# A change to a kernel

A Trainium2 kernel in raw Bass. Each change is traced through the code before it is run; then its result is given, and at the end why.

## The inputs

From the reference program:

~~~python
D_MODEL = 1024
BATCH = 1
SEQ = 256
DEPTH = 2
GRID_W = 64
HEAD_DIM = 64
N_HEADS_TOTAL = D_MODEL // HEAD_DIM
GROUP_HEADS = N_HEADS_TOTAL // 4
GROUP_KV_HEADS = GROUP_HEADS // 2
GQA_GROUP = GROUP_HEADS // GROUP_KV_HEADS
MIX_WIDTH = 4 * GROUP_HEADS * HEAD_DIM
ROPE_THETA = 10000.0
NORM_EPS = 1e-6
Q_BLOCK = 128
NEG_INF = -1e30
NA_WIN_ROWS = 8
NA_WIN_COLS = 16
MLA_Q_RANK = D_MODEL // 4
MLA_KV_RANK = D_MODEL // 8
MLA_NOPE = HEAD_DIM
MLA_ROPE = HEAD_DIM // 2
MLA_V = HEAD_DIM
SW_WINDOW = 128
D_FF = 2816
CONV_W = 3
SPLIT_SIZES = (
    GROUP_HEADS * HEAD_DIM, GROUP_HEADS * HEAD_DIM, GROUP_HEADS * HEAD_DIM,
    MLA_Q_RANK, MLA_KV_RANK, MLA_ROPE,
    GROUP_HEADS * HEAD_DIM, GROUP_KV_HEADS * HEAD_DIM, GROUP_KV_HEADS * HEAD_DIM,
    GROUP_HEADS * HEAD_DIM, GROUP_KV_HEADS * HEAD_DIM, GROUP_KV_HEADS * HEAD_DIM,
)
IN_COLS = sum(SPLIT_SIZES)
HEAD_DIM_2 = D_MODEL // 16
SB_HEADS = 6
ML_HEADS = 6
SG_GROUPS = 4
IN_WIDTH = sum(IN_SIZES)
def setup_inputs(seed=0):
    out = dict(first_inputs(seed))
    for name, value in second_inputs(seed + 1).items():
        if name != "x":
            out[name + "_2"] = value
    return out
def setup_inputs(seed=0):
    import zlib
    import numpy as np
    out = dict(_drawn_inputs(seed))
    spreads = {}
    factors = {'mla_q_gain': 2.866,
     'ax_q_gain': 3.139,
     'ax_k_gain': 3.065,
     'sw_sink': 8.0,
     'conv_b': 4.167,
     'norm1_g_2': 4.338,
     'sb_qn_g_2': 8.0,
     'sb_kn_g_2': 8.0,
     'ml_conv_b_2': 8.0,
     'ml_i_b_2': 64.0,
     'sg_vn_g_2': 8.0,
     'sg_b_2': 8.0,
     'out_g_2': 5.346,
     'norm2_g_2': 8.0}
    for name, (base, spread) in spreads.items():
        noise = np.random.default_rng([zlib.crc32(name.encode()), seed]).standard_normal(out[name].shape)
        drawn = base * np.exp(spread * noise) if base else spread * noise
        out[name] = jnp.asarray(drawn.astype(out[name].dtype))
    for name, factor in factors.items():
        out[name] = (out[name] * factor).astype(out[name].dtype)
    return out
~~~

## The kernel

This version passes the check below. Parts that the changes do not touch are left out, as marked.

~~~python
from collections import namedtuple
from contextlib import ExitStack
import numpy as np
import concourse.bass as bass
from concourse import mybir
F32 = mybir.dt.float32
F32R = mybir.dt.float32r
BF16 = mybir.dt.bfloat16
U32 = mybir.dt.uint32
ALU = mybir.AluOpType
ACT = mybir.ActivationFunctionType
AX = mybir.AxisListType.X
P = 128
T = 256
NT = T // P
D = 1024
KD = D // P
L = 2
HD = 64
# ... lines 20 to 28 left out
NF = FF // P
# ... lines 30 to 34 left out
PH = 8
TOPK = 16
NKEY = 128
# ... lines 38 to 48 left out
def build(nc, a, out, dbg=None, blocks=(1, 2)):
    with ExitStack() as ctx:
# ... lines 51 to 57 left out
        ARENA_N = 45824
        HT_AT = ARENA_N
        arena_bytes = -(-nc.sbuf_base // 32) * 32
        ARENA = sb("ARENA", [P, ARENA_N + 2 * KD * T])
        part_tensors = {}
        bank = [ctx.enter_context(nc.psum_tensor(f"bank{i}", [P, 512], F32)) for i in range(8)]
        SLOTS = 12
        PIECES, PIECE_N = 8, 2 * 512
        w_loaded = [nc.alloc_semaphore(f"w_loaded{q}") for q in range(PIECES)]
        row_loaded = [nc.alloc_semaphore(f"row_loaded{s}") for s in range(SLOTS)]
        semaphores = {}
        numbers_used = set()
        def S(name):
            if name not in semaphores:
                semaphores[name] = nc.alloc_semaphore(name, row_loaded[-1].num + 1 + len(semaphores))
                numbers_used.add(semaphores[name].num)
            return semaphores[name]
# ... lines 75 to 78 left out
        def view(ap, *dims, off=0):
            return bass.AP(ap.tensor, ap.offset + off, [list(ap.ap[0])] + [list(d) for d in dims])
# ... lines 81 to 87 left out
        ident = const("ident")
        def arena(at, n, parts=P):
            assert at + n <= ARENA_N + 2 * KD * T, (at, n)
            return ARENA[0:parts, at:at + n]
        def shaped(at, *shape):
            n = int(np.prod(shape))
            ap = arena(at, n)
            strides = [int(np.prod(shape[i + 1:])) for i in range(len(shape))]
            return view(ap, *zip(strides, shape))
# ... lines 97 to 104 left out
        def mm3(out_ap, w_hi, w_lo, x_hi, x_lo, start, stop):
            mm = nc.tensor.matmul
# ... lines 107 to 133 left out
        def post_norm(turn, done, out_bank, gain, gain_sem, mg, junk):
# ... lines 135 to 137 left out
            def act(act):
                act.wait_ge(*done)
                for t in range(NT):
                    for n in range(2):
                        if n == 1:
                            act.wait_ge(S(tag + "_scaled"), before + 2 * t + 1)
                        nc.scalar.activation(junk[:, 2 * t + n, :], out_bank[t][n][:, :], ACT.Square, scale=D ** -0.5,
                                             accum_out=ss[:, 2 * t + n:2 * t + n + 1]).then_inc(S(tag + "_squares"), 1)
# ... lines 146 to 153 left out
            def dve(dve):
                dve.wait_ge(*done)
# ... lines 156 to 164 left out
                for t in range(NT):
                    dve.wait_ge(S(tag + "_rstd"), before_x + t + 1)
                    nc.vector.scalar_tensor_tensor(X[:, t, :], mg[:, t, :], rstd[:, t:t + 1], X[:, t, :],
                                                   ALU.mult, ALU.add).then_inc(S(tag + "_x"), 1)
# ... lines 169 to 175 left out
        def pre_norm(tag, x_ready, l, which, xn, banks_read=None, first=4, turn=0, late=False):
# ... lines 177 to 180 left out
            def act_squares(act):
                for t in range(NT):
                    if x_ready:
                        act.wait_ge(*x_ready(t))
                    nc.scalar.activation(xn[:, t, :], X[:, t, :], ACT.Square, scale=D ** -0.5,
                                         accum_out=ss[:, t:t + 1]).then_inc(S(tag + "_squares"), 1)
# ... lines 187 to 202 left out
            def dve_low(dve, k0=0, k1=KD):
                for k in range(k0, k1):
                    dve.wait_ge(S(tag + "_hi"), before_k + k + 1)
                    nc.vector.scalar_tensor_tensor(HT_LO[:, k, :], bank[(k + first) % 8][:, 0:T], gain(k), HT_HI[:, k, :],
                                                   ALU.mult, ALU.subtract).then_inc(S(tag + "_lo"), 1)
# ... lines 208 to 228 left out
        def ring_linear(tag, w_view, raw_at, unit_at, chunks, ring):
            n_units = KD * len(chunks)
            def unit(n):
# ... lines 232 to 245 left out
            def high(act, n):
# ... lines 247 to 251 left out
                nc.scalar.copy(unit(n)[0], raw(n)).then_inc(S(tag + "_hi"), 1)
            def low(dve, n):
                dve.wait_ge(S(tag + "_hi"), n + 1)
                nc.vector.tensor_tensor(unit(n)[1], raw(n), unit(n)[0], ALU.subtract).then_inc(S(tag + "_lo"), 1)
# ... lines 256 to 272 left out
        def gated_ffn(tag, l, at, x_low):
# ... lines 274 to 298 left out
            def sp_down_early(sp):
                for s in range(2):
                    load_down(sp, s, s)
                sp.dma_start(arena(conv_at, NF * 8), a["conv_params"][l, :, :]).then_inc(s_("conv_loaded"), 16)
            def sp_rest(sp):
                with sp.Fori(1, NF // 2) as it:
                    for s in range(2):
                        j = it * 2 + s
                        sp.wait_ge(s_("up_lo"), it * 8 + 4 * (s - 1))
                        load_up(sp, j, s)
                        sp.wait_ge(s_("down_lo"), it * 4 + 2 * (s - 1))
                        load_down(sp, j, s)
            def pe_early(pe):
                pe.sem_inc(s_("up_used"), 2)
                pe.sem_inc(s_("down_used"), 2)
            def pe(pe):
                def up(s, j, first=False):
                    pe.wait_ge(s_("ubank_free"), j)
                    for u in range(4):
                        pe.wait_ge(s_("up_lo"), j * 4 + (u - 3))
                        side, half = u // 2, u % 2
# ... lines 320 to 352 left out
            def act_split_up(act, s, j, turn):
                act.wait_ge(s_(f"up_loaded{s}"), turn)
                act.wait_ge(s_("up_used"), j)
                for u in range(4):
                    nc.scalar.copy(up_hi[s][u], up_raw[s][:, u, :]).then_inc(s_("up_hi"), 1)
            def act_split_down(act, s, j, turn):
                act.wait_ge(s_(f"down_loaded{s}"), turn)
                act.wait_ge(s_("down_used"), j)
                for n in range(2):
                    nc.scalar.copy(down_hi[s][n], down_raw[s][:, n, :]).then_inc(s_("down_hi"), 1)
            def act_early(act):
                act.sem_inc(s_("ubank_free"), 2)
# ... lines 365 to 367 left out
            def act(act, fill):
# ... lines 369 to 378 left out
                def gelu(s, j):
                    act.wait_ge(s_("conv_ready"), j)
                    nc.scalar.activation(ge[s], cc[s][:, 0, :], ACT.Gelu_apprx_tanh).then_inc(s_("gelu_ready"), 1)
# ... lines 382 to 410 left out
            def dve_split_down(dve, s, j):
                for n in range(2):
                    dve.wait_ge(s_("down_hi"), j * 2 + (n - 1))
                    nc.vector.tensor_tensor(down_lo[s][n], down_raw[s][:, n, :], down_hi[s][n],
                                            ALU.subtract).then_inc(s_("down_lo"), 1)
# ... lines 416 to 456 left out
            return stage(sp_up_early=sp_up_early, sp_down_early=sp_down_early, sp_rest=sp_rest, pe_early=pe_early, pe=pe, act_early=act_early, act=act,
                         dve_early=dve_early, dve=dve, out_bank=[[bank[2 * t + n] for n in range(2)] for t in range(NT)],
                         done=(s_("down_used"), NF + 2))
# ... lines 460 to 471 left out
        def first_layers():
# ... lines 473 to 501 left out
            xn = shaped(post_gain_at + 2 * D, NT, D)
# ... lines 503 to 527 left out
            def mixing(l):
# ... lines 529 to 598 left out
                def act(act):
# ... lines 600 to 608 left out
                    def lat_squares():
                        act.drain()
                        for t in range(NT):
                            nc.scalar.activation(junk, z[:, t, B_CQ:B_CQ + 256], ACT.Square, accum_out=ssB[:, t:t + 1])
                            act.drain()
                            last = nc.scalar.activation(junk[:, 0:128], z[:, t, B_CKV:B_CKV + 128], ACT.Square,
                                                        accum_out=ssB[:, 2 + t:3 + t])
# ... lines 616 to 641 left out
                    def exps(h):
# ... lines 643 to 698 left out
                def dve(dve):
# ... lines 700 to 751 left out
                    def scaled(h):
# ... lines 753 to 755 left out
                        if masked[h]:
# ... lines 757 to 760 left out
                            add = bias[:, i, :, :] if kind == "na" else const("mask_sw", (T, NT), (1, T))
# ... lines 762 to 771 left out
                    def normalised(h):
# ... lines 773 to 777 left out
                        nc.vector.reciprocal(sums[:, h, :], sums[:, h, :]).then_inc(s_("att_recip"), 1)
# ... lines 779 to 781 left out
                    def low_part(pair):
                        dve.wait_ge(s_("att_hi"), pair + 1)
                        nc.vector.tensor_tensor(HT_LO[:, pair, :], bank[4 + pair % 2][:, 0:T], HT_HI[:, pair, :],
                                                ALU.subtract).then_inc(s_("att_lo"), 1)
# ... lines 786 to 825 left out
                def pe(pe):
# ... lines 827 to 859 left out
                    def scores(h):
# ... lines 861 to 875 left out
                    def turn(h):
# ... lines 877 to 1064 left out
            return ring
        def second_layers(ring):
# ... lines 1067 to 1073 stand in the diff
            heads_at = region(HEADS_AT, *[6 * T] * 4, NT * 384, NT * NH6 * 65, T, 4)
            sb_hi, sb_lo, ml_hi, ml_lo = [view(parts(at, 6 * T), (T, 6), (1, T)) for at in heads_at[0:4]]
            sbv = shaped(heads_at[4], NT, 384)
            vaug = shaped(heads_at[5], NT, NH6, 65)
            m_row, m_rows = ARENA[0:NH6, heads_at[6]:heads_at[6] + T], arena(heads_at[6], T)
            sgb = arena(heads_at[7], 4)
            z_at, qkc_at, qkm_at, sq_at, svg_at, conv_at, ifb_at = region(WQ_AT, NT * Z2, 6 * T, 6 * T, NT * 768, 256, 32, 2)
# ... lines 1081 to 1085 left out
            xn = shaped(XN_AT, NT, D)
# ... lines 1087 to 1116 left out
            def mixing_in(l, ring):
# ... lines 1118 to 1130 left out
                def unit(n):
# ... lines 1132 to 1139 left out
                def high(act, n):
# ... lines 1141 to 1145 left out
                    nc.scalar.copy(unit(n)[0], raw(n)).then_inc(S("in2_hi"), 1)
                def low(dve, n):
                    dve.wait_ge(S("in2_hi"), n + 1)
                    nc.vector.tensor_tensor(unit(n)[1], raw(n), unit(n)[0], ALU.subtract).then_inc(S("in2_lo"), 1)
# ... lines 1150 to 1188 left out
                def sb_high(act, g):
                    act.wait_ge(S("sb_turned"), 6)
                    nc.scalar.copy(sb_hi[:, g, :], bank[4 + g % 3][:, g // 3 * T:(g // 3 + 1) * T]).then_inc(S("sb_high"), 1)
                def sb_low(dve, g):
                    dve.wait_ge(S("sb_high"), 6)
                    nc.vector.tensor_tensor(sb_lo[:, g, :], bank[4 + g % 3][:, g // 3 * T:(g // 3 + 1) * T], sb_hi[:, g, :],
                                            ALU.subtract).then_inc(S("sb_low"), 1)
                def act(act, attend):
                    for n in range(UNITS, n_units):
# ... lines 1198 to 1223 left out
                        if (c, k) == (8, 7):
                            act.wait_ge(S("m_ready"), 1)
                            nc.scalar.activation(row(6), row(6), ACT.Exp, scale=-1.0).then_inc(S("em_ready"), 1)
# ... lines 1227 to 1233 left out
                        if (c, k) == (9, 7):
                            act.wait_ge(S("ml_silu"), 1)
                            nc.scalar.copy(ml_hi, qkm).then_inc(S("ml_high"), 1)
# ... lines 1237 to 1242 left out
                def dve(dve, attend):
# ... lines 1244 to 1256 left out
                    for n in range(UNITS, n_units):
# ... lines 1258 to 1306 left out
                        if (c, k) == (8, 5):
                            dve.drain()
                            tt(row(6), row(4), row(5), ALU.add).then_inc(S("m_ready"), 1)
# ... lines 1310 to 1338 left out
                    tt(ml_lo, qkm, ml_hi, ALU.subtract).then_inc(S("ml_low"), 1)
# ... lines 1340 to 1422 left out
            NPICK = PH * TOPK
            units = [(t, h) for t in range(NT) for h in range(PH)]
# ... lines 1425 to 1431 stand in the diff
            groups = [(0, (0, 2, 4)), (0, (1, 3, 5)), (1, (0, 2)), (1, (1, 3)), (1, (4, 5))]
            N_GROUPS = len(groups)
# ... lines 1434 to 1445 left out
            row_banks = [(bank[0], bank[1]), (bank[2], bank[3])]
# ... lines 1447 to 1450 left out
            HT = [shaped(HT_AT + t * 2 * D, KD, P) for t in range(NT)]
            wq_at = [WQ_AT + h % 4 * 2 * D for h in range(PH)]
            wq_at[4:6] = [UNIT_AT + s * 2 * D for s in (2, 3)]
            gain_row = arena(HT_AT + D, D)
            keysT = shaped(KEYS_AT, PH, 2, NKEY)
            gate_at, picked_at, dots_at, gelu_at, diag_at = region(GATES_AT, T, T, T, T, 4 * P)
            gate = shaped(gate_at, NT, NPICK)
            picked = shaped(picked_at, NT, NPICK).bitcast(U32)
            dots = shaped(dots_at, NT, NPICK)
# ... lines 1460 to 1465 stand in the diff
                pair = lambda at: shaped(at, 2, TOPK)
                return stage(rest=shaped(rest, 2, NKEY), sv=pair(sv), siu=pair(siu).bitcast(U32), si=pair(si),
                             best=arena(best, T), rest2=arena(rest2, T), bv=arena(bv, TOPK), bpu=arena(bpu, TOPK).bitcast(U32),
                             ku=pair(ku).bitcast(U32), kf=pair(kf), idx=pair(idx), number=arena(number, TOPK),
                             eq=shaped(eq_at, 2, TOPK, TOPK))
            choices = [choice(XN_AT + D, HT_AT + 7 * 512), choice(WORK_AT, WORK_AT + 1008)]
            Q_AT = WORK_AT + 1792
            q_ring = [shaped(Q_AT + i * 2 * T, 2, NT, P) for i in range(2)]
            sc = [shaped(Q_AT + 4 * T + (h + PH - 1) % PH * 4 * NKEY, 2, NT, NKEY) for h in range(PH)]
# ... lines 1475 to 1480 stand in the diff
            step_after_row = {1: 2, 17: 3, 21: 4, 25: 5, 29: 6, 33: 7, 49: 8, 65: 9, 81: 10}
            ADD_ROW, SUM_ROW, NORM_ROW, TURN_ROW, TAKE_ROW = 4, 6, 9, 9, 13
            def mixing_out(l, ring, next_loads):
# ... lines 1484 to 1512 left out
                mm = nc.tensor.matmul
# ... lines 1514 to 1524 left out
                def softplus(dve, j):
                    dve.wait_ge(S("sb_log"), j + 1)
                    nc.vector.scalar_tensor_tensor(lg[j], zs[j], 0.0, lg[j], ALU.max, ALU.add).then_inc(S("sb_softplus"), 1)
                def sb_arg(dve, j):
# ... lines 1529 to 1531 left out
                    nc.vector.tensor_tensor(blocks(zs[j], j), sums, blocks(zs[j], j), ALU.subtract).then_inc(S("sb_arg"), 1)
# ... lines 1533 to 1543 left out
                def sb_weight(act, j):
                    act.wait_ge(S("sb_arg"), j + 1)
                    nc.scalar.activation(lg[j], zs[j], ACT.Exp, scale=-1.0).then_inc(S("sb_weight"), 1)
                def score(to, j, i, kb, hi, lo, part):
                    t, heads = groups[j]
                    h = heads[i]
                    side = slice((h % 2) * HD, (h % 2 + 1) * HD)
# ... lines 1551 to 1553 left out
                def two_scores(to, j, hi, lo, done):
# ... lines 1555 to 1560 left out
                    even.then_inc(S(done), 1)
                    odd.then_inc(S(done), 1)
                def last_scores(pe, to, hi, lo, done):
                    for i in range(2):
# ... lines 1565 to 1567 left out
                        if i == 0:
                            last.then_inc(S(done + "_even"), 1)
                            pe.wait_ge(S(done + "_even"), 1)
                    last.then_inc(S(done), 1)
# ... lines 1572 to 1657 left out
                def loads_a_layer(i):
                    return 16 * slot_of.count(slot_of[i])
                def sp(sp):
# ... lines 1661 to 1666 left out
                    sp.dma_start(gain_row, a["norm2_g_2"][l:l + 1, :].broadcast_to([P, D])
                                 ).then_inc(S("x_gain_loaded"), 16)
                    sp.dma_start(arena(KEYS_AT, NSET * NKEY), a["keys_t"][l, :, :]).then_inc(S("keys_loaded"), 16)
                    sp.dma_start(base, a["layer_base"][l, :, :]).then_inc(S("base_loaded"), 16)
                    load_wq(sp, 1)
                    for h in range(2, 6):
                        load_wq(sp, h)
                    for h in range(6, PH):
# ... lines 1675 to 1683 stand in the diff
                        pool.wait_ge(S("x_sums"), t + 1)
# ... lines 1685 to 1691 stand in the diff
                        if i == 6:
                            pool.wait_ge(S("out2_done"), 2 * NT - 1)
                        if i == 8:
                            pool.wait_ge(S("out2_done"), 2 * NT)
                        if i == 0:
                            pool.wait_ge(S("picked_ready"), 1)
                        elif i == 8:
                            pool.wait_ge(S("picked_ready"), 2)
                        elif i % TOPK == 0:
                            pool.wait_ge(S("picked_ready"), i // TOPK + 2)
                        if row_before[i] is None:
                            if i >= FEW:
                                pool.wait_ge(S("q_filled"), len(steps))
                        else:
                            pool.wait_ge(S("row_used"), row_before[i] + 1)
# ... lines 1707 to 1715 stand in the diff
                        for i, h in enumerate(heads):
                            for kb in range(t + 1):
                                last = mm(to[:, h * n:(h + 1) * n], block(w, j, i, kb), v(kb, h), start=(kb == 0),
# ... lines 1719 to 1765 left out
                    def queries(s):
# ... lines 1767 to 1774 left out
                        for side in range(2):
                            w = shaped(wq_at[h] + side * D, KD, P)
                            for k in range(KD):
                                if len(ts) == NT:
                                    to, x = q_bank[:, side * T:(side + 1) * T], view(HT[0][:, k, :], (2 * D, NT), (1, P))
                                    to = view(to, (P, NT), (1, P))
                                else:
                                    at = side * T + ts[0] * P
                                    to, x = q_bank[:, at:at + P], HT[ts[0]][:, k, :]
                                last = mm(to, w[:, k, :], x, start=(k == 0), stop=(k == KD - 1), skip_group_check=True)
                        last.then_inc(S("q_filled"), 1)
                    def key_scores(s):
# ... lines 1787 to 1789 left out
                        if s >= 1:
                            pe.wait_ge(S("sc_taken"), s)
                        for side in range(2):
                            for t in ts:
                                last = mm(key_bank[:, (2 * side + t) * P:(2 * side + t + 1) * P], q_ring[s % 2][:, side, t, :],
                                          keysT[:, h, side, :], start=True, stop=True, skip_group_check=True)
                        last.then_inc(S("sc_filled"), 1)
                    def add_row(i):
                        t, c = rows[i]
# ... lines 1799 to 1808 stand in the diff
                    ml_values(0)
                    ml_values(1)
# ... lines 1811 to 1833 left out
                    turn_y(1)
                    out(1, 0)
# ... lines 1836 to 1845 stand in the diff
                                rows_in_a_loop(i0, count)
                        if i in inside:
# ... lines 1848 to 1855 left out
                def act(act):
# ... lines 1857 to 1876 left out
                    def x_squares(t):
                        for c in range(2):
                            act.wait_ge(S("x_added"), 2 * t + c + 1)
                            cols = slice(c * 512, (c + 1) * 512)
                            nc.scalar.activation(xn[:, t, cols], X[:, t, cols], ACT.Square, scale=D ** -0.5,
                                                 accum_out=xss[:, 2 * t + c:2 * t + c + 1]).then_inc(S("x_squares"), 1)
# ... lines 1883 to 1895 left out
                    def take_scores(s):
# ... lines 1897 to 1902 left out
                        last.then_inc(S("sc_taken"), 1)
                    def gate_exp(u):
                        t, h = units[u]
                        g = gate[:, t, h * TOPK:(h + 1) * TOPK]
                        act.wait_ge(S("gate_arg"), u + 1)
                        nc.scalar.activation(g, g, ACT.Exp, accum_out=gate_sum[:, u:u + 1]).then_inc(S("gate_exp"), 1)
                    def gelu(i):
                        t, c = rows[i]
                        act.wait_ge(S("dots_ready"), i + 1)
# ... lines 1912 to 1933 left out
                    y_root(1)
                    take_queries(1)
# ... lines 1936 to 1942 stand in the diff
                        if i == ADD_ROW:
                            x_squares(1)
# ... lines 1945 to 1948 left out
                        if i - 7 in step_after_row:
                            take_scores(step_after_row[i - 7])
# ... lines 1951 to 1956 stand in the diff
                    def ml_probs(j):
                        dve.wait_ge(S("ml_weight"), j + 1)
                        dve.wait_ge(S("ml_scores"), j + 1)
                        stt(mlw[j], used(ml_bank[j], j), HD ** -0.5, mlw[j], ALU.mult, ALU.mult).then_inc(S("ml_probs"), 1)
                    def y_sums(t):
# ... lines 1962 to 1975 left out
                        v.tensor_scalar(ss, ss, 1.0 / HD, EPS, ALU.mult, ALU.add).then_inc(S("y_sums"), 1)
# ... lines 1977 to 1993 left out
                    def add_mixed(t):
                        for c in range(2):
                            dve.wait_ge(S("out2_done"), 2 * t + c + 1)
                            xx = X[:, t, c * 512:(c + 1) * 512]
                            tt(xx, xx, out_banks[t][c][:, :], ALU.add).then_inc(S("x_added"), 1)
                    def x_sum(t):
                        dve.wait_ge(S("x_squares"), 2 * t + 2)
                        v.tensor_scalar(xss[:, 2 * t:2 * t + 1], xss[:, 2 * t:2 * t + 1], xss[:, 2 * t + 1:2 * t + 2], EPS,
                                        ALU.add, ALU.add).then_inc(S("x_sums"), 1)
                    def normed(t):
# ... lines 2004 to 2006 left out
                        stt(xn[:, t, :], X[:, t, :], x_rstd[:, t:t + 1], gain_row, ALU.mult, ALU.mult
                            ).then_inc(S("x_xn"), 1)
                    def take_x(t):
                        dve.wait_ge(S("x_turned"), 2 * t + 2)
                        tt(HT[t][:, 4:8, :], view(out_banks[t][1][:, :], (P, 4), (1, P)),
# ... lines 2012 to 2025 stand in the diff
                        dve.drain()
                        for side in range(2):
                            v.max_index(w.siu[:, side, 8:16], w.sv[:, side, 8:16], w.rest[:, side, :])
                        v.tensor_tensor(view(w.best, (16, 16), (1, 16)), view(w.sv[:, 0, 0:1], (1, 16), (0, 16)),
# ... lines 2030 to 2036 stand in the diff
                        v.max_index(w.bpu[:, 0:8], w.bv[:, 0:8], w.best)
# ... lines 2038 to 2057 stand in the diff
                        dve.drain()
                        v.tensor_scalar(ku[:, 0, :], bpu, 4, None, ALU.logical_shift_right)
                        v.tensor_scalar(ku[:, 1, :], bpu, 15, None, ALU.bitwise_and)
# ... lines 2061 to 2063 left out
                        v.tensor_tensor(eq, view(w.kf[:, 0, c0:c0 + 1], (TOPK, 2), (1, n), (0, TOPK)),
                                        const("iota", (0, 2), (0, n), (1, TOPK)), ALU.is_equal)
                        dve.drain()
                        v.tensor_tensor(eq, eq, view(w.si, (TOPK, 2), (0, n), (1, TOPK)), ALU.mult)
                        dve.drain()
                        v.reduce_sum(idx, eq, AX)
                        dve.drain()
# ... lines 2071 to 2078 stand in the diff
                        dve.wait_ge(S("gate_exp"), u + 1)
                        v.reciprocal(gate_sum[:, u:u + 1], gate_sum[:, u:u + 1])
                        dve.drain()
                        v.tensor_scalar(g, g, gate_sum[:, u:u + 1], None, ALU.mult)
                        dve.drain()
                    def row_dots(i):
                        t, c = rows[i]
                        u = slot[slot_of[i]][:, 0:D]
                        dve.wait_ge(row_loaded[slot_of[i]], l * loads_a_layer(i) + 16 * (in_slot[i] + 1))
                        v.tensor_tensor_reduce(u, u, xn[:, t, :], 1.0, 0.0, ALU.mult, ALU.add, dots[:, t, c:c + 1]
                                               ).then_inc(S("dots_ready"), 1)
                    def diagonal(i):
                        t, c = rows[i]
                        if i % TOPK == 0:
                            normalise(i // TOPK)
                        dve.wait_ge(S("gelu_ready"), i + 1)
                        if i >= N_DIAG:
# ... lines 2096 to 2103 stand in the diff
                    ml_probs(0)
                    ml_probs(1)
# ... lines 2106 to 2127 left out
                    y_sums(1)
                    y_scaled(1)
# ... lines 2130 to 2136 stand in the diff
                            numbers(1)
                        row_dots(i)
                        if i >= 1:
                            diagonal(i - 1)
# ... lines 2141 to 2148 left out
                        u = i // TOPK + AHEAD
                        if i % TOPK == 11 and u < len(units):
                            first_choice(u)
                        if i % TOPK == 15 and u < len(units):
# ... lines 2153 to 2161 stand in the diff
                             suffix_sums=suffix_sums, ml_rows=ml_rows, ml_scores=ml_scores, gates=gates, gated=gated,
                             ml_weight=ml_weight)
            for l in range(L):
# ... lines 2165 to 2169 left out
                pre = pre_norm("pre2", None, l, 2, xn, first=0, late=True)
# ... lines 2171 to 2238 left out
    before = p[:, None] < p
# ... lines 2240 to 2255 left out
def lay_out(i):
# ... lines 2257 to 2277 left out
    rows = np.stack([window[:, :, 7 - q:11 - q] for q in range(4)], axis=2)
# ... lines 2279 to 2299 left out
def kernel(**inputs):
# ... lines 2301 to 2303 left out
    arrays, args = {}, {}
    for name, v in lay_out(inputs).items():
        arrays[f"in_{name}"] = v
        args[name] = nc.dram_tensor(f"in_{name}", v.shape, mybir.dt.from_np(v.dtype), kind="ExternalInput").ap()
# ... lines 2308 to 2311 left out
~~~

## The check

Each version is built for the chip and then run in the instruction-level simulator with its race detector on. The run must end, and the outputs must be finite and agree with the reference within bounds. A version can fail by a data race, a semaphore race, a deadlock, NaN or inf, wrong values, a read of memory that it has not written, or a refusal by the build. The simulator fills memory that was never written with NaN and refuses most reads of bytes that still belong to an earlier tile.

## Change 1, to the kernel above

~~~diff
--- before.py
+++ after.py
@@ -1067,7 +1067,9 @@
             HEADS_AT, WQ_AT, XN_AT, KEYS_AT, GATES_AT, WORK_AT = 16384, 24576, 32768, 34816, 36864, 38688
             SLOTS_AT = ([UNIT_AT + s * 2 * D for s in (0, 1)] + [HEADS_AT + s * 2 * D for s in range(4)]
                         + [RING_AT + s * 2 * D for s in range(4)] + [UNIT_AT + s * 2 * D for s in (2, 3)])
+            SLOTS_AT += [WQ_AT + s * 2 * D for s in range(4)]
             slot = [arena(at, 2 * D) for at in SLOTS_AT]
+            late_home = [12, 13, 14, 15, 6, 7, 8, 9, 10, 11, 0, 1, 2, 3, 4, 5]
             def region(at, *sizes):
                 starts = [at + sum(sizes[:i]) for i in range(len(sizes))]
                 return starts
@@ -1425,7 +1427,9 @@
             rows = [(t, h * TOPK + k) for t, h in units for k in range(TOPK)]
             AHEAD = 2
             FEW, N_FEW = 10, 110
-            slot_of = [i % FEW if i < N_FEW else (i - N_FEW) % SLOTS for i in range(len(rows))]
+            LATE = NPICK
+            slot_of = [i % FEW if i < N_FEW else (i - N_FEW) % SLOTS if i < LATE else late_home[i % TOPK]
+                       for i in range(len(rows))]
             in_slot = [slot_of[:i].count(slot_of[i]) for i in range(len(rows))]
             row_before = [max([j for j in range(i) if slot_of[j] == slot_of[i]], default=None) for i in range(len(rows))]
             table = a["uv_rows"]
@@ -1460,6 +1464,10 @@
             gelu_dots = shaped(gelu_at, NT, NPICK)
             N_DIAG = 4
             diag = [arena(diag_at + i * P, P) for i in range(N_DIAG)]
+            late_diag = [arena(HT_AT + r * P, P) for r in range(TOPK)]
+            late_dots, late_gelu = dots[:, 1, 0:TOPK], gelu_dots[:, 1, 0:TOPK]
+            gate_raw, gate_now = gate[:, 1, 0:TOPK], gate[:, 1, TOPK:2 * TOPK]
+            picked_next, picked_now = picked[:, 1, TOPK:2 * TOPK], picked[:, 1, 2 * TOPK:3 * TOPK]
             def choice(at, eq_at):
                 (rest, sv, siu, si, best, rest2, bv, bpu, ku, kf, idx,
                  number) = region(at, 2 * NKEY, 2 * TOPK, 2 * TOPK, 2 * TOPK, T, T, TOPK, TOPK, 2 * TOPK, 2 * TOPK, 2 * TOPK, TOPK)
@@ -1475,6 +1483,9 @@
             base_at, gate_sum_at = region(EXTRA_AT + NCONST2 + P, 16, len(units))
             base = arena(base_at, 1)
             gate_sum = arena(gate_sum_at, len(units))
+            late_sc = shaped(Q_AT + 4 * T + 4 * NKEY, 6, 2, NT, NKEY)
+            scores_now = shaped(HT_AT + TOPK * P, 2, NKEY)
+            first_late = LATE // TOPK
             steps = ([(h, (0,)) for h in range(3)] + [(3, (0, 1))] + [(h, (1,)) for h in range(3)]
                      + [(h, (0, 1)) for h in range(4, PH)])
             step_of = {(t, h): i for i, (h, ts) in enumerate(steps) for t in ts}
@@ -1675,9 +1686,9 @@
                         sp.wait_ge(S("q_filled"), step_of[1, h - 4] + 1)
                         load_wq(sp, h)
                     if next_loads:
-                        sp.wait_ge(S("row_used"), 250)
+                        sp.wait_ge(S("row_used"), LATE + 10)
                         next_loads(sp, 0, PIECES // 2)
-                        sp.wait_ge(S("row_used"), 252)
+                        sp.wait_ge(S("row_used"), LATE + 12)
                         next_loads(sp, PIECES // 2, PIECES)
                 def pool(pool):
                     def x_root(t):
@@ -1685,7 +1696,7 @@
                         nc.gpsimd.tensor_tensor(x_rstd[:, t:t + 1], xss[:, 2 * t:2 * t + 1], HALF[:, 0:1], ALU.pow
                                                 ).then_inc(S("x_rstd"), 1)
                     x_root(0)
-                    for i, (t, c) in enumerate(rows):
+                    for i, (t, c) in enumerate(rows[:LATE + TOPK]):
                         if i == 2:
                             pool.wait_ge(S("sb_values"), N_GROUPS)
                             pool.wait_ge(S("ml_values"), N_GROUPS)
@@ -1707,9 +1718,21 @@
                         nc.gpsimd.indirect_dma_start(
                             out=slot[slot_of[i]], out_offset=None, in_=table[:, :],
                             in_offset=bass.IndirectOffsetOnAxis(ap=picked[:, t, c:c + 1], axis=0)
-                        ).then_inc(row_loaded[slot_of[i]], 16)
+                        ).then_inc(row_loaded[slot_of[i]] if i < LATE else S(f"late_loaded{i % TOPK}"), 16)
                         if i == SLOTS + SUM_ROW - 3:
                             x_root(1)
+                    with pool.Fori(0, len(units) - first_late - 1) as it:
+                        pool.wait_ge(S("late_numbers"), 1)
+                        pool.sem_inc(S("late_numbers"), -1)
+                        nc.gpsimd.tensor_copy(picked_now, picked_next)
+                        pool.drain()
+                        for r in range(TOPK):
+                            pool.wait_ge(S("slot_free"), 1)
+                            pool.sem_inc(S("slot_free"), -1)
+                            nc.gpsimd.indirect_dma_start(
+                                out=slot[late_home[r]], out_offset=None, in_=table[:, :],
+                                in_offset=bass.IndirectOffsetOnAxis(ap=picked_now[:, r:r + 1], axis=0)
+                            ).then_inc(S(f"late_loaded{r}"), 16)
                 def pe(pe):
                     def values(to, n, j, w, v):
                         t, heads = groups[j]
@@ -1799,10 +1822,10 @@
                         pe.wait_ge(S("diagonals_waiting"), 1)
                         nc.tensor.sem_inc(S("diagonals_waiting"), -1)
                         for n in range(2):
-                            last = mm(row_banks[t][n][:, :], diag[i % N_DIAG],
+                            last = mm(row_banks[t][n][:, :], diag[i % N_DIAG] if i < LATE else late_diag[i % TOPK],
                                       slot[slot_of[i]][:, D + n * 512:D + (n + 1) * 512],
                                       start=(c == 0), stop=(c == NPICK - 1), skip_group_check=True)
-                        last.then_inc(S("row_used"), 1)
+                        last.then_inc(S("slot_free") if LATE <= i < len(rows) - TOPK else S("row_used"), 1)
                     sb_scores(pe, 2)
                     sb_values(0)
                     sb_values(1)
@@ -1836,10 +1859,10 @@
                     out(1, 1)
                     def rows_in_a_loop(i0, count):
                         with nc.tensor.Fori(0, count):
-                            for i in range(i0, i0 + SLOTS):
+                            for i in range(i0, i0 + TOPK):
                                 add_row(i)
-                    looped = [(132, 10)]
-                    inside = [i for i0, count in looped for i in range(i0, i0 + count * SLOTS)]
+                    looped = [(LATE + TOPK, len(units) - first_late - 2)]
+                    inside = [i for i0, count in looped for i in range(i0, i0 + count * TOPK)]
                     for i in range(len(rows)):
                         for i0, count in looped:
                             if i == i0:
@@ -1936,7 +1959,18 @@
                     take_scores(1)
                     take_y(1)
                     gate_exp(0)
-                    for i in range(len(rows)):
+                    def late_gelus(done, args=None, scores=None):
+                        for r in range(TOPK):
+                            act.wait_ge(S("dots_ready"), done + (r + 1))
+                            nc.scalar.activation(late_gelu[:, r:r + 1], late_dots[:, r:r + 1], ACT.Gelu_apprx_tanh
+                                                 ).then_inc(S("late_gelu"), 1)
+                            if r == 4 and args is not None:
+                                act.wait_ge(S("gate_arg"), args)
+                                nc.scalar.activation(gate_raw, gate_raw, ACT.Exp,
+                                                     accum_out=gate_sum[:, first_late:first_late + 1]).then_inc(S("gate_exp"), 1)
+                            if r == 9 and scores is not None:
+                                nc.scalar.copy(scores_now, scores).then_inc(S("scores_now"), 1)
+                    for i in range(LATE):
                         gelu(i)
                         if i == 3:
                             gate_exp(1)
@@ -1951,6 +1985,11 @@
                         u = i // TOPK + 1
                         if i % TOPK == 1 and AHEAD <= u < len(units):
                             gate_exp(u)
+                    n_late = len(units) - first_late
+                    with act.Fori(0, n_late - 2) as it:
+                        late_gelus(it * TOPK + LATE, it + (first_late + 2), late_sc[:, it, :, 1, :])
+                    late_gelus(LATE + TOPK * (n_late - 2), len(units))
+                    late_gelus(LATE + TOPK * (n_late - 1))
                 def dve(dve):
                     v = nc.vector
                     tt, stt = v.tensor_tensor, v.scalar_tensor_tensor
@@ -2012,14 +2051,15 @@
                            view(x_gain(4), (1, 4), (0, P)), ALU.mult).then_inc(S("ht_dve"), 1)
                     def first_choice(u):
                         t, h = units[u]
-                        w = choices[u >= AHEAD]
                         dve.wait_ge(S("sc_taken"), step_of[t, h] + 1)
+                        first_choice_of(choices[u >= AHEAD], [sc[h][:, side, t, :] for side in range(2)])
+                    def first_choice_of(w, scores):
                         for side in range(2):
-                            v.max(w.sv[:, side, 0:8], sc[h][:, side, t, :])
+                            v.max(w.sv[:, side, 0:8], scores[side])
                         dve.drain()
                         for side in range(2):
-                            v.max_index(w.siu[:, side, 0:8], w.sv[:, side, 0:8], sc[h][:, side, t, :])
-                            v.match_replace(w.rest[:, side, :], w.sv[:, side, 0:8], sc[h][:, side, t, :], -3e38)
+                            v.max_index(w.siu[:, side, 0:8], w.sv[:, side, 0:8], scores[side])
+                            v.match_replace(w.rest[:, side, :], w.sv[:, side, 0:8], scores[side], -3e38)
                         dve.drain()
                         for side in range(2):
                             v.max(w.sv[:, side, 8:16], w.rest[:, side, :])
@@ -2030,7 +2070,8 @@
                                         view(w.sv[:, 1, 0:1], (0, 16), (1, 16)), ALU.add)
                         dve.drain()
                     def best_eight(u):
-                        w = choices[u >= AHEAD]
+                        best_eight_of(choices[u >= AHEAD])
+                    def best_eight_of(w):
                         v.max(w.bv[:, 0:8], w.best)
                         v.tensor_copy(view(w.si, (1, 2 * TOPK)), view(w.siu, (1, 2 * TOPK)))
                         dve.drain()
@@ -2038,20 +2079,25 @@
                     def next_eight(u):
                         t, h = units[u]
                         w = choices[u >= AHEAD]
+                        next_eight_of(w)
+                        if u <= first_late:
+                            gate_args(w, gate[:, t, h * TOPK:(h + 1) * TOPK])
+                        dve.drain()
+                    def next_eight_of(w):
                         v.match_replace(w.rest2, w.bv[:, 0:8], w.best, -3e38)
                         dve.drain()
                         v.max(w.bv[:, 8:16], w.rest2)
                         dve.drain()
                         v.max_index(w.bpu[:, 8:16], w.bv[:, 8:16], w.rest2)
-                        v.tensor_scalar(gate[:, t, h * TOPK:(h + 1) * TOPK], w.bv, w.bv[:, 0:1], None, ALU.subtract
-                                        ).then_inc(S("gate_arg"), 1)
-                        dve.drain()
+                    def gate_args(w, to):
+                        v.tensor_scalar(to, w.bv, w.bv[:, 0:1], None, ALU.subtract).then_inc(S("gate_arg"), 1)
                     def second_choice(u):
                         best_eight(u)
                         next_eight(u)
                     def numbers(u, c0=0, n=TOPK):
                         t, h = units[u]
-                        w = choices[u >= AHEAD]
+                        numbers_of(choices[u >= AHEAD], picked[:, t, h * TOPK + c0:h * TOPK + c0 + n], c0, n)
+                    def numbers_of(w, to, c0=0, n=TOPK, done="picked_ready"):
                         ku, kf, idx = [view(x[:, 0, c0:c0 + 1], (TOPK, 2), (1, n)) for x in (w.ku, w.kf, w.idx)]
                         bpu, number = w.bpu[:, c0:c0 + n], w.number[:, c0:c0 + n]
                         eq = view(w.eq[:, 0, 0:1, 0:1], (n * TOPK, 2), (TOPK, n), (1, TOPK))
@@ -2071,8 +2117,7 @@
                         v.scalar_tensor_tensor(number, idx[:, 0, :], float(NKEY), idx[:, 1, :], ALU.mult, ALU.add)
                         dve.wait_ge(S("base_loaded"), 16)
                         dve.drain()
-                        v.tensor_scalar(picked[:, t, h * TOPK + c0:h * TOPK + c0 + n], number, base, None, ALU.add
-                                        ).then_inc(S("picked_ready"), 1)
+                        v.tensor_scalar(to, number, base, None, ALU.add).then_inc(S(done), 1)
                     def normalise(u):
                         t, h = units[u]
                         g = gate[:, t, h * TOPK:(h + 1) * TOPK]
@@ -2096,8 +2141,39 @@
                             dve.wait_ge(S("row_used"), i - N_DIAG + 1)
                         v.tensor_scalar(diag[i % N_DIAG], ident, gelu_dots[:, t, c:c + 1], gate[:, t, c:c + 1],
                                         ALU.mult, ALU.mult).then_inc(S("diagonals_waiting"), 1)
+                    def late_unit(loads, exps, choose=True, numbered=True):
+                        w = choices[1]
+                        for r in range(TOPK):
+                            u = slot[late_home[r]][:, 0:D]
+                            dve.wait_ge(S(f"late_loaded{r}"), loads)
+                            v.tensor_tensor_reduce(u, u, xn[:, 1, :], 1.0, 0.0, ALU.mult, ALU.add, late_dots[:, r:r + 1]
+                                                   ).then_inc(S("dots_ready"), 1)
+                            if r == 0:
+                                dve.wait_ge(S("gate_exp"), exps)
+                                v.reciprocal(gate_sum[:, first_late:first_late + 1], gate_sum[:, first_late:first_late + 1])
+                                dve.drain()
+                                v.tensor_scalar(gate_now, gate_raw, gate_sum[:, first_late:first_late + 1], None, ALU.mult)
+                                dve.drain()
+                            else:
+                                late_diagonal(r - 1)
+                            if r == 3 and numbered:
+                                gate_args(w, gate_raw)
+                                numbers_of(w, picked_next, done="late_numbers")
+                            if r == 11 and choose:
+                                dve.wait_ge(S("scores_now"), 1)
+                                dve.sem_inc(S("scores_now"), -1)
+                                first_choice_of(w, [scores_now[:, side, :] for side in range(2)])
+                            if r == 15 and choose:
+                                best_eight_of(w)
+                                next_eight_of(w)
+                        late_diagonal(TOPK - 1)
+                        dve.sem_inc(S("late_gelu"), -TOPK)
+                    def late_diagonal(r):
+                        dve.wait_ge(S("late_gelu"), r + 1)
+                        v.tensor_scalar(late_diag[r], ident, late_gelu[:, r:r + 1], gate_now[:, r:r + 1],
+                                        ALU.mult, ALU.mult).then_inc(S("diagonals_waiting"), 1)
                     def add_out(t):
-                        dve.wait_ge(S("row_used"), (t + 1) * NPICK)
+                        dve.wait_ge(S("row_used"), (LATE, LATE + TOPK)[t])
                         for n in range(2):
                             xx = X[:, t, n * 512:(n + 1) * 512]
                             v.tensor_tensor(xx, xx, row_banks[t][n][:, :], ALU.add)
@@ -2130,7 +2206,7 @@
                     take_y(1)
                     next_eight(0)
                     numbers(0, 8, 8)
-                    for i in range(len(rows)):
+                    for i in range(LATE):
                         if i == 4:
                             first_choice(1)
                             second_choice(1)
@@ -2153,9 +2229,14 @@
                             second_choice(u)
                         if i % TOPK == 3 and AHEAD <= u - 1 < len(units):
                             numbers(u - 1)
-                        if i == NPICK + 4:
-                            add_out(0)
-                    diagonal(len(rows) - 1)
+                    diagonal(LATE - 1)
+                    dve.wait_ge(S("sc_taken"), len(steps))
+                    n_late = len(units) - first_late
+                    with dve.Fori(0, n_late - 2) as it:
+                        late_unit(it * 16 + 16, it + (first_late + 1))
+                    late_unit(16 * (n_late - 1), len(units) - 1, choose=False)
+                    add_out(0)
+                    late_unit(16 * n_late, len(units), choose=False, numbered=False)
                     add_out(NT - 1)
                 return stage(load_out=load_out, sp=sp, pool=pool, pe=pe, act=act, dve=dve, scaled=scaled, softplus=softplus,
                              sb_arg=sb_arg, magnitudes=magnitudes, logs=logs, sb_weight=sb_weight, sb_scores=sb_scores,
~~~

### Trace

1. The hunks in order.
 - `SLOTS_AT` gains slots 12..15 at `WQ_AT + s*2*D`, and `late_home` maps r=0..15 to a slot.
 - `LATE = NPICK` = 128. `slot_of` sends rows 128..255 to `late_home[i % 16]`.
 - New views: `late_diag`, `late_dots`, `late_gelu`, `gate_raw`, `gate_now`, `picked_next`, `picked_now`, `late_sc`, `scores_now`. `first_late` = 8.
 - SP waits on `row_used` for 138 and 140.
 - Pool unrolls rows 0..143, then loops 7 trips. Late loads increment `late_loaded{r}`.
 - PE uses `late_diag`, and `slot_free` or `row_used`. Its loop body is 16 rows.
 - ACT gets `late_gelus`.
 - DVE splits its helpers, adds `late_unit`, and moves `add_out(0)`.

2. Is the new slot memory free? Slots 12..15 cover 24576..32768, the wq homes. Rows 128..131 have `row_before` None, so Pool waits `q_filled >= len(steps)`, which is 3+1+3+4 = 11, after every query matmul. Slots 6..11 were last used by rows 116..121 and slots 0..5 by rows 122..127. Rows 132..143 wait for `row_used` 117..128, and PE gives 128 of those. This closes.

3. Is the HT reuse safe? `late_diag` covers HT_AT..+2048, which is HT[0] and `gain_row`. `scores_now` covers +2048..2304, inside HT[1]. DVE waits `sc_taken >= 11` before the first late diagonal; that follows all key scores and so all queries. `gain_row` is read by DVE itself, earlier. `choices[0]` keeps its eq at +3584, with no overlap.

4. Do the score views match? `sc[h]` sits at offset (h+7)%8 times 512. Unit 10 is h=2, offset 512, and `late_sc` starts at `4*NKEY` = 512. Trip 0 takes h=2, trip 5 takes h=7. ACT copies after r=9 and DVE waits at r=11, by which time ten gelus have their dots. No cycle there.

5. Gate counts. Static `next_eight` gives `gate_arg` for units 0..8, 9 in all; ACT exps reach 9. Trip 0 waits `gate_exp >= 9`, normalises into `gate_now`, then at r=3 makes argument 10. ACT waits for 10 after r=4 and makes exp 10. Trip 5 waits for 14, the seventh unit for 15 and the last for 16. The arguments total 9+7 = 16. Consistent.

6. `late_gelu` falls by 16 after DVE has waited for 16. ACT's next increment needs a `dots_ready` of the following unit, which is issued after that decrement. `dots_ready` runs 128+1 to 256 against `it * TOPK + LATE + r + 1`. It closes.

7. Can `late_diag[r]` be overwritten while PE reads it? PE finishes row (n,r) and increments `slot_free`; Pool takes it and loads row (n+1,r); DVE waits `late_loaded{r}` before the dot and the diagonal. Increments cover rows 128..239, 7*16 = 112, and Pool takes 7*16. The chain holds.

8. Does the early load touch live slots? Pieces 0..3 cover 4096 elements of the ring, slots 6 and 7, rows r=4,5 of the last unit, finished at `row_used` 134. The wait is 138. Slots 8 and 9 finish at 136 and the wait is 140. `add_out` waits for 128 and 144, and PE gives 128+16.

9. May `picked_now` be overwritten while a gather still needs it? Pool copies after `late_numbers`, which DVE raises after waiting only for loads 0..3 of the current unit. Gathers r=4..15 are issued before the copy in Pool order but may be incomplete. The Trainium skill says Q7 cores compute SWDGE descriptors from the Pool queue; it does not say when an index operand is released. This remains a possible hazard, not a certain one.

10. Now the static loads across layers. The unchanged lines are `return 16 * slot_of.count(slot_of[i])` and `dve.wait_ge(row_loaded[slot_of[i]], l * loads_a_layer(i) + 16 * (in_slot[i] + 1))`. The term with `l` makes `row_loaded` cumulative: in the code before the change every row incremented it, and a reset semaphore could not meet layer 1's waits. After the change rows 128..255 increment `late_loaded{r}` instead, yet `slot_of` still lists them.

11. Count slot 0. Rows 0,10,...,100 are 11 loads, rows 110 and 122 make 13, and late r=10 in 8 units makes 21 in `slot_of.count`. Layer 0 adds 13*16 = 208 to `row_loaded[0]`. In layer 0 the l term is 0: row 0 waits for 16, row 122 for 208. That layer proceeds.

12. Layer 1, row 0: the wait is 21*16 + 16 = 352. Pool's row-0 gather brings the value to 208 + 16 = 224. The next gather into slot 0 is row 10, which waits `row_used >= 1`. That needs PE's row 0, which needs `diagonals_waiting`, raised by DVE in `diagonal(0)`, after `row_dots(0)` and `row_dots(1)`. DVE is stuck in `row_dots(0)`. The shortfall is 128, from 8 loads counted and never made on this semaphore. `for l in range(L)` with L = 2 reaches it.

13. Could an unseen clear save it? A clear to zero leaves 16 against 352, worse. `late_loaded` waits have no layer term, like the other `S(...)` waits such as `dots_ready`; this matches named semaphores restarting per layer. The reset lines are left out, but neither reading supplies the 128.

14. Ranking: the hang in layer 1 holds on every schedule. The `picked_now` reuse would come earlier, but only if the gather's index read is held open past issue. The forecast is a deadlock, with DVE waiting on `row_loaded[0]` at the second layer's first row.

Verdict before the run: it deadlocks (chance of passing: 4 in 100).

### Result

The version failed with a data race.

~~~text
RaceCondition: Single-core race (core 0)
WRITE(ARENA) without proper synchronization with prior op READ(ARENA) that updates late_loaded4 to 32, but this WRITE only waited on late_loaded4 >= 16 since its last clear or decrement (176 increments before that are not counted).
Prior Instruction I-6302 :  PL DMACopy out=[dt.float32@ARENA_set:[[49920, 128], [1, 2048]]] in=[dt.float32@in_uv_rows_set:[[2048, 32768], [1, 2048]], dt.uint32@ARENA_set+37284:[[49920, 128], [1, 1]], R[Pool_last_index_6300]] queue=qPoolDynamic mode=Copy oob_is_err=True cce_op=AluOpType.bypass single_packet=False ant_dge_precooked=False  update:S[late_loaded4]+=16
Current Instruction I-6276 :  PL TensorCopy out=[dt.uint32@ARENA_set+37280:[[49920, 128], [1, 16]]] in=[dt.uint32@ARENA_set+37264:[[49920, 128], [1, 16]]] 
~~~

## Trying a fix

Step 9 named it: I-6302 reads 37284, `picked_now` for r=4, until `late_loaded4` reaches 32, while `tensor_copy` I-6276 inherits only 16. Pool must wait for all 16 gathers before overwriting. The shortfall of steps 10 to 12 in `loads_a_layer` needs mending too.

~~~diff
--- before.py
+++ after.py
@@ -1668,5 +1668,5 @@
                                  ).then_inc(S(f"wq_loaded{h}"), 16)
                 def loads_a_layer(i):
-                    return 16 * slot_of.count(slot_of[i])
+                    return 16 * slot_of[:LATE].count(slot_of[i])
                 def sp(sp):
                     sp.wait_ge(S("in2_used"), KD * len(in_chunks))
@@ -1725,4 +1725,6 @@
                         pool.wait_ge(S("late_numbers"), 1)
                         pool.sem_inc(S("late_numbers"), -1)
+                        for r in range(TOPK):
+                            pool.wait_ge(S(f"late_loaded{r}"), it * 16 + 16)
                         nc.gpsimd.tensor_copy(picked_now, picked_next)
                         pool.drain()
~~~

Before trip `it`, each `late_loaded{r}` has one static load and `it` looped loads, exactly `it * 16 + 16`. Those gathers need only earlier `slot_free` increments, so the waits close no cycle, and the next increments follow them in Pool order. Layer 1's row 0 now waits for 208 + 16 = 224 on `row_loaded[0]`, which arrives. The remaining risk is another race, in the counted-down semaphores or the reused slots, that this one hid. Chance of passing: 77 in 100.

The patched version failed with a semaphore race.

~~~text
SemaphoreRace: Pool (I-11770) drains, which waits for semaphore $156 late_loaded0 to reach 144, the software DGE's count for the DMAs it queued on it, but the semaphore is at 16 after being decremented or cleared without a dma_reset: on hardware Pool is still waiting (dma_reset the semaphore before clearing it).
~~~

### A second try, on top of the first

The run shows the `picked_now` race gone; another fault that it hid now shows. The message puts `late_loaded0` at 16 after a clear, while the software DGE's count is 144: layer 0's 8 gathers gave 128, layer 1's first gives 16. So semaphores made by `S` are likely cleared between layers in left-out code, and Pool's `drain` before the loop's gathers cannot finish. Change 1 set it off by sending Pool's DMAs to `S(f"late_loaded{r}")`; before it they used `row_loaded`, whose waits carry `l`. A repair needs semaphores that are not cleared. Using `row_loaded` per slot, with four more for slots 12 to 15, needs fewer new numbers than sixteen kept `late_loaded` ones. The original `loads_a_layer` is then right again, since late rows count there too.

~~~diff
--- before.py
+++ after.py
@@ -65,5 +65,5 @@
         PIECES, PIECE_N = 8, 2 * 512
         w_loaded = [nc.alloc_semaphore(f"w_loaded{q}") for q in range(PIECES)]
-        row_loaded = [nc.alloc_semaphore(f"row_loaded{s}") for s in range(SLOTS)]
+        row_loaded = [nc.alloc_semaphore(f"row_loaded{s}") for s in range(SLOTS + 4)]
         semaphores = {}
         numbers_used = set()
@@ -1668,5 +1668,8 @@
                                  ).then_inc(S(f"wq_loaded{h}"), 16)
                 def loads_a_layer(i):
-                    return 16 * slot_of[:LATE].count(slot_of[i])
+                    return 16 * slot_of.count(slot_of[i])
+                def late_base(r):
+                    s = late_home[r]
+                    return 16 * (l * slot_of.count(s) + slot_of[:LATE].count(s))
                 def sp(sp):
                     sp.wait_ge(S("in2_used"), KD * len(in_chunks))
@@ -1719,5 +1722,5 @@
                             out=slot[slot_of[i]], out_offset=None, in_=table[:, :],
                             in_offset=bass.IndirectOffsetOnAxis(ap=picked[:, t, c:c + 1], axis=0)
-                        ).then_inc(row_loaded[slot_of[i]] if i < LATE else S(f"late_loaded{i % TOPK}"), 16)
+                        ).then_inc(row_loaded[slot_of[i]], 16)
                         if i == SLOTS + SUM_ROW - 3:
                             x_root(1)
@@ -1726,5 +1729,5 @@
                         pool.sem_inc(S("late_numbers"), -1)
                         for r in range(TOPK):
-                            pool.wait_ge(S(f"late_loaded{r}"), it * 16 + 16)
+                            pool.wait_ge(row_loaded[late_home[r]], it * 16 + (late_base(r) + 16))
                         nc.gpsimd.tensor_copy(picked_now, picked_next)
                         pool.drain()
@@ -1735,5 +1738,5 @@
                                 out=slot[late_home[r]], out_offset=None, in_=table[:, :],
                                 in_offset=bass.IndirectOffsetOnAxis(ap=picked_now[:, r:r + 1], axis=0)
-                            ).then_inc(S(f"late_loaded{r}"), 16)
+                            ).then_inc(row_loaded[late_home[r]], 16)
                 def pe(pe):
                     def values(to, n, j, w, v):
@@ -2148,5 +2151,5 @@
                         for r in range(TOPK):
                             u = slot[late_home[r]][:, 0:D]
-                            dve.wait_ge(S(f"late_loaded{r}"), loads)
+                            dve.wait_ge(row_loaded[late_home[r]], loads + late_base(r))
                             v.tensor_tensor_reduce(u, u, xn[:, 1, :], 1.0, 0.0, ALU.mult, ALU.add, late_dots[:, r:r + 1]
                                                    ).then_inc(S("dots_ready"), 1)
~~~

Every Pool gather again increments a semaphore whose waits run on across layers. Slot 0 has 13 static loads and 8 late ones: its first late wait is 224 in layer 0, and layer 1's row 0 waits for 352, which 21 loads plus one supply. Slots 12 to 15 count 8 a layer. The risk is the four extra numbers, which shift every semaphore made by `S`, and a left-out line that relies on twelve; a later race in layer 1 is less likely. Chance of passing: 82 in 100.

The patched version passed the check.

The pass confirms both repairs together; neither the `loads_a_layer` mend nor the final Pool waits ran alone, and no chip was used. The patch cures the races, giving up overlap between a copy and the previous unit's gathers. "Pool must wait" is too strong: a second index buffer could serve. "need only earlier `slot_free` increments" is false: looped gathers also need `late_numbers`, static ones `row_used` or `q_filled`. "A repair needs semaphores that are not cleared" is too strong: the message itself names a `dma_reset` before the clear. The clear's place was guessed from left-out lines.

## Why change 1 failed

The rule that decides the first run is the message's: a gather's index read ends only at its completion increment. Pool order does not supply that completion, and the `pool.drain()` after the copy comes too late for it. Before the change nothing was at stake, since each row's gather read its own column of `picked` and no copy overwrote a column in use.

The second run's rule is that the software DGE keeps its own count of the DMAs queued on a semaphore. Clearing or decrementing that semaphore without a `dma_reset` leaves its value behind the count, and a later drain on Pool waits for the count. Before the change the printed row gathers incremented `row_loaded`, whose waits grow with `l` instead of restarting.

Chip harm from the first fault is unclear. The Trainium skill's GPSIMD page says that consecutive Pool instructions are no barrier between Q7 cores and that a pair of cores builds the descriptors.

The trace in hindsight. Step 9 reached the exact pair, then closed it with "This remains a possible hazard, not a certain one". It left open that the index operand might be released at issue. The step had already shown that no completion wait covers r=4 to 15. With the race detector on, an uncovered read is enough. The GPSIMD page's warning about consecutive Pool instructions also argued against relying on queue order.

Step 14 then ranked a later hang first, although it said the reuse "would come earlier". The copy in trip 1 of layer 0 precedes any layer-1 wait.

The arithmetic of steps 10 to 12 recounts correctly, but that hang was never run: the first try mended it along with the race, and the patched version counts every row on `row_loaded` again.

Step 13 saw that the `late_loaded` waits have no layer term and took this as matching "named semaphores restarting per layer". That suits `dots_ready`, which an engine increments. It does not suit a semaphore that Pool's DMAs increment, unless a `dma_reset` comes before the clear, as the second run's message says.

To carry over. When a loop reuses a buffer holding the indices of indirect DMAs, check that the overwrite has waited for the completion of every gather that reads it, not just the first few. Rank such an uncovered reuse by when it is met, ahead of a hang in a later layer. When DMAs queued by Pool move to a new semaphore, check also whether it is cleared or decremented without a `dma_reset`, between layers for instance.
